# A change to a kernel

A Trainium2 kernel in Tile for eight cores. Each change is traced through the code before it is run; then its result is given, and at the end why.

## The inputs

From the reference program:

~~~python
D_MODEL = 1024
BATCH = 1
SEQ = 2048
DEPTH = 1
CHUNK = 64
Q_BLOCK = 128
EPS = 1e-6
FOX_HEADS = 8
FOX_HD = 64
FOX_W = FOX_HEADS * FOX_HD
MLA_HEADS = 8
MLA_NOPE = 64
MLA_ROPE = 32
MLA_V = 64
Q_LORA = 256
KV_LORA = 128
ROPE_THETA = 10000.0
MLA_W = MLA_HEADS * MLA_V
MIX_W = FOX_W + MLA_W
IN_SIZES = (FOX_W, FOX_W, FOX_W, FOX_HEADS, Q_LORA, KV_LORA, MLA_ROPE)
IN_COLS = int(sum(IN_SIZES))
IN_SPLITS = [int(s) for s in np.cumsum(IN_SIZES)[:-1]]
D_FF = 4 * D_MODEL
kernel_name = "hymba_fox_mla_sqrelu_block"
_drawn_inputs = setup_float32
def setup_float32(seed: int = 0) -> dict:
    key = jax.random.key(0)
    ks = jax.random.split(key, 16)
    L = DEPTH
    def w(k, shape, fan_in):
        return jax.random.normal(k, shape, jnp.float32) * fan_in ** -0.5
    def gain(k, shape):
        return 1.0 + 0.05 * jax.random.normal(k, shape, jnp.float32)
    return {
        "x": jax.random.normal(ks[0], (BATCH, SEQ, D_MODEL), jnp.float32),
        "g_mix": gain(ks[1], (L, D_MODEL)),
        "w_in": w(ks[2], (L, D_MODEL, IN_COLS), D_MODEL),
        "b_f": 3.0 + 0.5 * jax.random.normal(ks[3], (L, FOX_HEADS), jnp.float32),
        "g_q": gain(ks[4], (L, Q_LORA)),
        "w_q_up": w(ks[5], (L, Q_LORA, MLA_HEADS * (MLA_NOPE + MLA_ROPE)), Q_LORA),
        "g_kv": gain(ks[6], (L, KV_LORA)),
        "w_kv_up": w(ks[7], (L, KV_LORA, MLA_HEADS * (MLA_NOPE + MLA_V)), KV_LORA),
        "w_o": w(ks[8], (L, MIX_W, D_MODEL), MIX_W),
        "g_mlp": gain(ks[9], (L, D_MODEL)),
        "w_ff1": w(ks[10], (L, D_MODEL, D_FF), D_MODEL),
        "w_ff2": w(ks[11], (L, D_FF, D_MODEL), D_FF),
        "g_final": gain(ks[12], (D_MODEL,)),
    }
def setup_float32(seed=0):
    import zlib
    import numpy as np
    out = dict(_drawn_inputs(seed))
    spreads = {}
    factors = {'g_mix': 2.825, 'g_q': 8.0, 'g_kv': 8.0, 'g_mlp': 4.827}
    for name, (base, spread) in spreads.items():
        noise = np.random.default_rng([zlib.crc32(name.encode()), seed]).standard_normal(out[name].shape)
        drawn = base * np.exp(spread * noise) if base else spread * noise
        out[name] = __import__('jax').numpy.asarray(drawn.astype(out[name].dtype))
    for name, factor in factors.items():
        out[name] = (out[name] * factor).astype(out[name].dtype)
    return out
def setup_inputs():
    return {k: jnp.asarray(v).astype(jnp.bfloat16) for k, v in setup_float32(0).items()}
~~~

## The kernel

This version passes the check below.

~~~python
from contextlib import ExitStack
import numpy as np
import concourse.bass as bass
from concourse import mybir
from concourse.replica_groups import get_cc_xor_peer_info
F32 = mybir.dt.float32
F16 = mybir.dt.float16
BF = mybir.dt.bfloat16
ALU = mybir.AluOpType
ACT = mybir.ActivationFunctionType
AX = mybir.AxisListType
GROUPS = [list(range(8))]
def input_shard_spec():
    return {}
def _consts():
    pos = np.arange(2048, dtype=np.float32)
    inv = (np.float32(10000.0) ** (-np.arange(16, dtype=np.float32) / np.float32(16))).astype(np.float32)
    ang = (pos[:, None] * inv[None, :]).astype(np.float32)
    cos, sin = np.cos(ang).astype(np.float32), np.sin(ang).astype(np.float32)
    c32 = np.concatenate([cos, cos], axis=1).T
    s32 = np.concatenate([sin, sin], axis=1).T
    csT = np.stack([np.tile(c32, (4, 1)), np.tile(s32, (4, 1))], axis=1).reshape(128, 4096)
    csR = np.concatenate([cos, cos, -sin, sin], axis=1).copy()
    ident = np.eye(128, dtype=np.float32)
    q = np.arange(128)[:, None]
    k = np.arange(128)[None, :]
    mf = np.where(k > q, -1e30, 0.0).astype(np.float32)
    mm = np.where((k // 64) > (q // 64), -1e30, 0.0).astype(np.float32)
    big = np.concatenate([ident, mf, mm], axis=1)
    a = np.arange(16) % 2 * 8 + np.arange(16) // 2
    U = (a[:, None] < a[None, :]).astype(np.float32)
    augf = np.zeros((33, 8, 2, 2, 128), np.float32)
    augf[0, :, 0], augf[1, :, 0] = -64.0, -1.0
    augf[2, :, 1], augf[3, :, 1] = 64.0, 1.0
    augf[32, :, 1] = -1.0
    augm = np.zeros((2, 8, 2, 2, 128), np.float32)
    augm[0, :, 1] = -1.0
    augm[1, :, 0, :, 0:64] = 1.0
    augm[1, :, 1, :, 64:128] = -60000.0
    augf, augm = (a.transpose(0, 2, 1, 3, 4) for a in (augf, augm))
    return csT, csR, big, U, augf.reshape(33, 4096), augm.reshape(2, 4096)
def kernel(tc, ins, outs):
    nc = tc.nc
    out = outs[0]
    csT, csR, big_np, U_np, augf_np, augm_np = _consts()
    with ExitStack() as es:
        def sb(name, bufs=1, **kw):
            return es.enter_context(tc.sbuf_pool(name=name, bufs=bufs, **kw))
        main = sb("main")
        qkp = tc.sbuf_pool(name="qk", bufs=1, side="right")
        qk = qkp.__enter__()
        ps = {
            n: es.enter_context(tc.psum_pool(name=f"ps_{n}", bufs=k)) for n, k in (("s", 2), ("g", 2), ("a", 2), ("m", 1), ("f", 1))
        }
        PE, POOL, DVE, ACTE = (getattr(mybir.EngineType, n) for n in ("PE", "Pool", "DVE", "Activation"))
        def pt(n, shape=(128, 512), dt=F32):
            return ps[n].tile(list(shape), dt, name=n)
        turn = [0]
        def pany():
            turn[0] += 1
            return pt("sga"[turn[0] % 3])
        qkf = qk.tile([128, 2, 8, 2, 128], F16, name="QKF")
        qkm = qk.tile([128, 2, 8, 2, 128], F16, name="QKM")
        QKF, QKM = (a[:].rearrange("p w r t i -> p r w t i") for a in (qkf, qkm))
        VALL = qk.tile([128, 8, 2, 2, 65], F16, name="VALL")
        FALL = main.tile([16, 128], F32, name="FALL")
        OTA = main.tile([128, 8, 128], F16, name="OTA")
        OTB = main.tile([128, 8, 128], F16, name="OTB")
        OT = [OTA, OTB]
        YA = nc.dram_tensor("ya", [8, 128, 1024], BF)
        ccs = ExitStack()
        cc = ccs.enter_context(
            tc.collective(
                replica_groups=GROUPS,
                sems=9,
                shared_outs=[qkf[0:64], qkm[0:96], VALL[:], FALL[:], OTA[:], OTB[:], YA[:, :, :]],
            )
        )
        def after(ins, dep):
            if dep is not None:
                tc.add_manual_dep(
                    ins.ins, dep.ins.name,
                    mybir.DependencyInfo(mybir.DependencyClass.Sync, mybir.DependencyReason.DATA), reason="paced load",
                )
        d_big = nc.inline_tensor(big_np.astype(mybir.dt.np(BF)), name="cbig")
        d_U = nc.inline_tensor(U_np, name="cU")
        d_csT = nc.inline_tensor(csT, name="ccsT")
        d_csR = nc.inline_tensor(csR, name="ccsR")
        d_augf = nc.inline_tensor(augf_np.astype(np.float16), name="caugf")
        d_augm = nc.inline_tensor(augm_np.astype(np.float16), name="caugm")
        p1 = tc.sbuf_pool(name="p1", bufs=1, side="right")
        p1c = p1.__enter__()
        bigc = main.tile([128, 384], BF, name="bigc")
        win = p1c.tile([128, 8, 1960], BF, name="win")
        win_d = ins["w_in"][0].rearrange("(k p) c -> p k c", p=128)
        xs = [main.tile([128, 1024], BF, name=f"x{t}") for t in range(2)]
        gall = p1c.tile([19, 128], BF, name="gall")
        warm = p1c.tile([128, 512], BF, name="warm")
        nc.vector.memset(warm[:], 0.0)
        nc.vector.memset(qkf[96:128], 0.0)
        nc.vector.memset(qkm[96:128], 0.0)
        pid = nc.scalar.partition_id()
        for t in range(2):
            nc.scalar.dma_start(out=xs[t][:], in_=ins["x"][0, bass.ds(pid * 128 + t * 1024, 128), :])
        nc.sync.dma_start(out=bigc[:], in_=d_big[:, :])
        nc.sync.dma_start(out=gall[0:8], in_=ins["g_mix"][0].rearrange("(k p) -> k p", p=128))
        nc.sync.dma_start(out=gall[8:10], in_=ins["g_q"][0].rearrange("(k p) -> k p", p=128))
        nc.sync.dma_start(out=gall[10:11], in_=ins["g_kv"][0].rearrange("(k p) -> k p", p=128))
        nc.sync.dma_start(out=gall[11:19], in_=ins["g_mlp"][0].rearrange("(k p) -> k p", p=128))
        nc.sync.dma_start(out=win[:, :, 1536:1960], in_=win_d[:, :, 1536:1960])
        csr = main.tile([128, 2, 64], F32, name="csr")
        cst = p1c.tile([128, 2, 2, 128], F32, name="cst")
        bf_ = main.tile([8, 1], F32, name="bf")
        bfh = main.tile([8, 1], BF, name="bfh")
        U = main.tile([16, 16], F32, name="U")
        gfin = main.tile([128, 1024], BF, name="gfin")
        pid_g = nc.gpsimd.partition_id()
        nc.gpsimd.dma_start(out=csr[:], in_=d_csR[:, :].rearrange("(t r) c -> r t c", t=2)[bass.ds(pid_g * 128, 128), :, :])
        nc.sync.dma_start(out=bfh[:], in_=ins["b_f"][0].rearrange("(k p) -> k p", p=1))
        for lo in (0, 256, 512, 768):
            nc.sync.dma_start(out=win[:, :, lo:lo + 256], in_=win_d[:, :, lo:lo + 256])
        nc.gpsimd.dma_start(
            out=cst[:].rearrange("p w t i -> p (w t) i"),
            in_=d_csT[:, :].rearrange("c (w r) -> c w r", w=4)[:, :, bass.ds(pid_g * 128, 128)],
        )
        wqr = p1c.tile([128, 2, 8, 96], BF, name="wqr")
        wkr = p1c.tile([128, 8, 2, 64], BF, name="wkr")
        wqn = p1c.tile([128, 2, 512], BF, name="wqn")
        wqp = p1c.tile([128, 2, 2, 256], BF, name="wqp")
        wkv = p1c.tile([128, 2, 8, 64], BF, name="wkv")
        nc.sync.dma_start(
            out=wqr[:].rearrange("p k h c -> p k (h c)"), in_=ins["w_q_up"][0].rearrange("(k p) c -> p k c", p=128)
        )
        nc.sync.dma_start(out=wkr[:].rearrange("p h w d -> p (h w d)"), in_=ins["w_kv_up"][0])
        nc.sync.dma_start(out=U[:], in_=d_U[:, :])
        nc.sync.dma_start(out=qkf[64:97].rearrange("p w r t i -> p (w r t i)"), in_=d_augf[:, :])
        for n, row in enumerate((96, 127)):
            nc.sync.dma_start(out=qkm[row:row + 1].rearrange("p w r t i -> p (w r t i)"), in_=d_augm[n:n + 1, :])
        nc.sync.dma_start(out=win[:, :, 1024:1536], in_=win_d[:, :, 1024:1536])
        idb = bigc[:, 0:128]
        maskf = bigc[:, 128:256]
        maskm = bigc[:, 256:384]
        id16 = main.tile([128, 128], F16, name="id16")
        gT = main.tile([128, 19], F32, name="gT")
        gm, glat, gml = gT[:, 0:8], gT[:, 8:11], gT[:, 11:19]
        mhalf = main.tile([128, 2], F32, name="mhalf")
        ones16 = main.tile([16, 128], F32, name="ones16")
        sV = p1c.tile([128, 8, 2, 2, 65], F16, name="sV")
        wA = sb("wA")
        wo = wA.tile([128, 8, 1024], BF, name="wo")
        W1 = [wA.tile([128, 8, 1024], BF, name=f"W1_{c}") for c in range(3)]
        junk = p1c.tile([128, 1024], BF, name="junk")
        def rms(ss, n):
            r = main.tile([128, n], F32, name="rstd", bufs=4)
            nc.gpsimd.tensor_scalar(out=r[:], in0=ss[:], scalar1=1e-6, scalar2=None, op0=ALU.add)
            nc.gpsimd.tensor_tensor(out=r[:], in0=r[:], in1=mhalf[:, 0:n], op=ALU.pow)
            return r
        front = ExitStack()
        front.enter_context(tc.manual_schedule(engines={PE, POOL, DVE, ACTE}))
        wp = pt("a")
        for i in range(10):
            nc.tensor.matmul(wp[:], warm[:, 0:128], warm[:], start=True, stop=True)
        nc.gpsimd.memset(mhalf[:], -0.5)
        nc.gpsimd.memset(ones16[:], 1.0)
        nc.gpsimd.memset(sV[:, :, :, :, 64:65], 1.0)
        nc.vector.tensor_copy(id16[:], idb)
        nc.scalar.preload_act_table_set("natural_log_exp_and_others")
        hT = p1c.tile([128, 8, 2, 128], F16, name="hT")
        gp = pt("m", (128, 19), BF)
        nc.tensor.transpose(gp[:], gall[:], bigc[0:19, 0:19])
        for i in range(2):
            nc.tensor.matmul(wp[:], warm[:, 0:128], warm[:], start=True, stop=True)
        for t in range(2):
            ss = main.tile([128, 1], F32, name="ss", bufs=4)
            nc.scalar.activation(junk[:], xs[t][:], ACT.Square, scale=1.0 / 32, accum_out=ss[:])
            r = rms(ss, 1)
            dr = p1c.tile([128, 128], F16, name="dr", bufs=2)
            nc.vector.tensor_scalar(out=dr[:], in0=idb, scalar1=r[:, 0:1], scalar2=None, op0=ALU.mult)
            if t == 0:
                nc.vector.tensor_copy(gT[:], gp[:])
            for e in range(2):
                tp = pt("sg"[e], (128, 4, 128))
                for k in range(4):
                    nc.tensor.matmul(
                        tp[:, k, :], xs[t][:, (e * 4 + k) * 128:(e * 4 + k + 1) * 128], dr[:], start=True, stop=True
                    )
                nc.vector.tensor_tensor(
                    out=hT[:, e * 4:e * 4 + 4, t, :], in0=tp[:],
                    in1=gm[:, e * 4:e * 4 + 4].unsqueeze(2).to_broadcast([128, 4, 128]), op=ALU.mult,
                )
        def hTk(k):
            return hT[:, k].rearrange("p t i -> p (t i)")
        latT = p1c.tile([128, 3, 2, 128], F16, name="latT")
        krT = p1c.tile([128, 2, 128], F16, name="krT")
        z = p1c.tile([8, 256], F32, name="z")
        lns = []
        def latents(t):
            pl = pt("a")
            for k in range(8):
                nc.tensor.matmul(pl[:, 0:424], hT[:, k, t, :], win[:, k, 1536:1960], start=(k == 0), stop=(k == 7))
            ss = main.tile([128, 2], F32, name="ss2", bufs=2)
            nc.scalar.activation(junk[:, 0:256], pl[:, 8:264], ACT.Square, scale=1.0 / 16, accum_out=ss[:, 0:1])
            nc.scalar.activation(
                junk[:, 256:384], pl[:, 264:392], ACT.Square, scale=float(128 ** -0.5), accum_out=ss[:, 1:2]
            )
            r = rms(ss, 2)
            ln = p1c.tile([128, 424], F16, name="ln", bufs=2)
            t1 = p1c.tile([128, 32], F32, name="t1", bufs=2)
            t2 = p1c.tile([128, 32], F32, name="t2", bufs=2)
            nc.vector.tensor_copy(ln[:, 416:424], pl[:, 0:8])
            nc.vector.tensor_tensor(out=t1[:], in0=pl[:, 392:424], in1=csr[:, t, 0:32], op=ALU.mult)
            nc.vector.tensor_tensor(out=t2[:, 0:16], in0=pl[:, 408:424], in1=csr[:, t, 32:48], op=ALU.mult)
            nc.vector.tensor_tensor(out=t2[:, 16:32], in0=pl[:, 392:408], in1=csr[:, t, 48:64], op=ALU.mult)
            nc.vector.tensor_tensor(out=ln[:, 384:416], in0=t1[:], in1=t2[:], op=ALU.add)
            nc.vector.tensor_scalar(out=ln[:, 0:256], in0=pl[:, 8:264], scalar1=r[:, 0:1], scalar2=None, op0=ALU.mult)
            nc.vector.tensor_scalar(out=ln[:, 256:384], in0=pl[:, 264:392], scalar1=r[:, 1:2], scalar2=None, op0=ALU.mult)
            lns.append(ln)
        def latents_T(t):
            ln = lns[t]
            tp = pt("f", (128, 4, 128), F16)
            nc.tensor.transpose(tp[0:40, 3, :], ln[:, 384:424], id16[:])
            for k in range(3):
                nc.tensor.transpose(tp[:, k, :], ln[:, k * 128:(k + 1) * 128], id16[:])
            nc.vector.tensor_scalar(
                out=z[:, t * 128:(t + 1) * 128], in0=tp[32:40, 3, :], scalar1=bf_[:, 0:1], scalar2=None, op0=ALU.add
            )
            nc.vector.tensor_copy(krT[64:96, t, :], tp[0:32, 3, :])
            nc.vector.tensor_tensor(
                out=latT[:, :, t, :], in0=tp[:, 0:3, :], in1=glat.unsqueeze(2).to_broadcast([128, 3, 128]), op=ALU.mult
            )
        def latk(k):
            return latT[:, k].rearrange("p t i -> p (t i)")
        sF = p1c.tile([64, 8, 512], F16, name="sF")
        def foxqk(w, cp):
            pq = pany()
            for j in range(2):
                lo = w * 512 + (cp * 2 + j) * 128
                for k in range(8):
                    nc.tensor.matmul(
                        pq[:, j * 256:(j + 1) * 256], win[:, k, lo:lo + 128], hTk(k), start=(k == 0), stop=(k == 7)
                    )
            pv = pq[:].rearrange("p (j f) -> p j f", j=2)
            dst = sF[:, cp * 4:cp * 4 + 4, w * 256:(w + 1) * 256].rearrange("p (j e) f -> p j e f", e=2)
            nc.scalar.copy(dst[:, :, 0, :], pv[0:64])
            nc.vector.tensor_copy(dst[:, :, 1, :], pv[64:128])
        def send_qk(dst, rows, src, w, sem):
            inc = cc.remote_dma_broadcast_einops(
                dst[0:rows, w].rearrange("p r t i -> p r (t i)"), src[0:rows, :, w * 256:(w + 1) * 256],
                remote_sem=cc.sems[sem], rearrange="R p S f -> S p R f",
            )
            cc.wait_inc(cc.sems[sem], inc, acquire=[dst[0:rows, w]])
        def tok(b):
            return b % 8, b // 8
        SC = (0.125, float(96 ** -0.5))
        order = [(0, 0), (0, 1), (0, 2), (0, 3), (0, 4), (0, 5), (1, 0), (1, 1), (1, 2), (1, 3), (0, 6), (1, 4), (0, 7),
                 (1, 5), (1, 6), (1, 7)]
        order += [(hd, b) for b in range(8, 16) for hd in range(2)]
        m16s, mxs, PTs, avs, o_sb = {}, {}, {}, {}, {}
        def s_unit(i, c):
            hd, b = order[i]
            QK = QKF if hd == 0 else QKM
            K = 128 if hd == 0 else 127
            R, t = tok(b)
            q = QK[0:K, R, 0, t, :]
            nch = b // 4 + 1
            if c == 0:
                m16s[i] = main.tile([128, 1], F16, name="m16", bufs=8)
                if nch > 1:
                    mxs[i] = main.tile([128, 4], F32, name="mx", bufs=8)
            n = min(4, b + 1 - c * 4)
            Rc, tc_ = tok(c * 4)
            s = pt("s")
            last = c == nch - 1
            if hd == 0:
                nc.tensor.matmul(
                    s[:, 0:n * 128], q, QK[0:K, Rc:Rc + n, 1, tc_, :], start=True, stop=not last, skip_group_check=True
                )
                if last:
                    nc.tensor.matmul(
                        s[:, (n - 1) * 128:n * 128], idb, maskf, start=False, stop=True, skip_group_check=True
                    )
            else:
                m = n - 1 if last else n
                if m:
                    nc.tensor.matmul(s[:, 0:m * 128], q, QK[0:K, Rc:Rc + m, 1, tc_, :], start=True, stop=True)
                if last:
                    nc.tensor.matmul(
                        s[:, m * 128:n * 128], QK[:, R, 0, t, :], QK[:, R, 1, t, :], start=True, stop=True
                    )
            dst = m16s[i][:, 0:1] if nch == 1 else mxs[i][:, c:c + 1]
            nc.vector.tensor_reduce(out=dst, in_=s[:, 0:n * 128], axis=AX.X, op=ALU.max)
            if last and nch > 1:
                nc.vector.tensor_reduce(out=m16s[i][:, 0:1], in_=mxs[i][:, 0:nch], axis=AX.X, op=ALU.max)
        units = [(i, g) for i, (hd, b) in enumerate(order) for g in range(b // 4 + 1)]
        first = {}
        for u, (i, g) in enumerate(units):
            first.setdefault(i, u)
        latents(0)
        latents(1)
        nc.vector.tensor_copy(bf_[:], bfh[:])
        foxqk(0, 0)
        latents_T(0)
        for k in range(2):
            pr = wqp[:, k].rearrange("p w (h c) -> p w h c", c=32)
            nc.vector.tensor_copy(pr[:, 0], wqr[:, k, :, 64:96])
            nc.vector.tensor_scalar(
                out=pr[:, 1, :, 0:16], in0=wqr[:, k, :, 80:96], scalar1=-1.0, scalar2=None, op0=ALU.mult
            )
            nc.vector.tensor_copy(pr[:, 1, :, 16:32], wqr[:, k, :, 64:80])
        foxqk(0, 1)
        latents_T(1)
        az = p1c.tile([8, 256], F32, name="az")
        lf = p1c.tile([8, 256], F32, name="lf")
        nc.vector.scalar_tensor_tensor(out=az[:], in0=z[:], scalar=-1.0, in1=z[:], op0=ALU.mult, op1=ALU.max)
        nc.scalar.activation(az[:], az[:], ACT.Exp, scale=-1.0)
        nc.scalar.activation(az[:], az[:], ACT.Ln, bias=1.0)
        nc.vector.scalar_tensor_tensor(out=lf[:], in0=z[:], scalar=0.0, in1=az[:], op0=ALU.min, op1=ALU.subtract)
        inc = cc.remote_dma_broadcast_einops(
            FALL[:], lf[:], remote_sem=cc.sems[0], rearrange="R S (t i) -> S (R t) i", sizes={"t": 2}
        )
        cc.wait_inc(cc.sems[0], inc, acquire=[FALL[:]])
        sM = p1c.tile([128, 8, 512], F16, name="sM")
        nc.gpsimd.tensor_copy(
            sM[64:96, :, 256:512], krT[64:96].rearrange("p t i -> p (t i)").unsqueeze(1).to_broadcast([32, 8, 256])
        )
        send_qk(qkf, 64, sF, 0, 1)
        foxqk(1, 0)
        for k in range(2):
            nc.scalar.copy(wqn[:, k].rearrange("p (h c) -> p h c", c=64), wqr[:, k, :, 0:64])
        foxqk(1, 1)
        nc.scalar.copy(wkv[:, 1], wkr[:, :, 1])
        nc.scalar.copy(wkv[:, 0], wkr[:, :, 0])
        send_qk(qkf, 64, sF, 1, 7)
        cs = main.tile([16, 128], F32, name="cs")
        nc.vector.tensor_tensor_scan(
            out=cs[:], data0=ones16[:], data1=FALL[:], initial=0.0, op0=ALU.mult, op1=ALU.add
        )
        def forget_rows():
            po = pt("m", (128, 1))
            nc.tensor.matmul(po[0:16, :], U[:], cs[:, 127:128], start=True, stop=True)
            off = main.tile([16, 1], F32, name="off")
            nc.vector.tensor_copy(off[:], po[0:16, :])
            nc.vector.tensor_scalar(out=cs[:], in0=cs[:], scalar1=off[:, 0:1], scalar2=8.0, op0=ALU.add, op1=ALU.mult)
            cp_ = main.tile([16, 2, 128], F16, name="cp")
            nc.vector.tensor_scalar(out=cp_[:, 0, :], in0=cs[:], scalar1=1.0 / 64, scalar2=None, op0=ALU.mult)
            nc.vector.scalar_tensor_tensor(
                out=cp_[:, 1, :], in0=cp_[:, 0, :], scalar=-64.0, in1=cs[:], op0=ALU.mult, op1=ALU.add
            )
            for w in range(2):
                for row, side in ((64 + w, 1), (66 + w, 0)):
                    nc.sync.dma_start(
                        out=qkf[row:row + 1, side].rearrange("p r t i -> p (r t) i"),
                        in_=cp_[:, w, :],
                    )
        forget_rows()
        for c in range(2):
            pq = pany()
            for w in range(2):
                for k in range(2):
                    nc.tensor.matmul(
                        pq[:, w * 256:(w + 1) * 256], wqp[:, k, w, c * 128:(c + 1) * 128], latk(k),
                        start=(k == 0), stop=(k == 1),
                    )
            tab = p1c.tile([128, 2, 256], F32, name="tab", bufs=2)
            nc.vector.tensor_tensor(
                out=tab[:], in0=pq[:].rearrange("p (w f) -> p w f", w=2), in1=cst[:].rearrange("p w t i -> p w (t i)"),
                op=ALU.mult,
            )
            qr = p1c.tile([128, 256], F16, name="qr", bufs=2)
            nc.vector.tensor_tensor(out=qr[:], in0=tab[:, 0], in1=tab[:, 1], op=ALU.add)
            for j in range(4):
                nc.vector.tensor_copy(sM[64:96, c * 4 + j, 0:256], qr[j * 32:(j + 1) * 32])
        for src in range(2):
            if src == 1:
                send_qk(qkm, 96, sM, 0, 2)
            for cp in range(2):
                pk = pany()
                for j in range(2):
                    c = cp * 2 + j
                    o = pk[:, j * 256:(j + 1) * 256]
                    if src == 0:
                        for k in range(2):
                            nc.tensor.matmul(o, wqn[:, k, c * 128:(c + 1) * 128], latk(k), start=(k == 0), stop=(k == 1))
                    else:
                        wk = wkv[:, 0, c * 2:c * 2 + 2].rearrange("p h d -> p (h d)")
                        nc.tensor.matmul(o, wk, latk(2), start=True, stop=True)
                pv = pk[:].rearrange("p (j f) -> p j f", j=2)
                dst = sM[0:64, cp * 4:cp * 4 + 4, src * 256:(src + 1) * 256].rearrange("p (j e) f -> p j e f", e=2)
                nc.scalar.copy(dst[:, :, 0, :], pv[0:64])
                if cp == 0 and src == 0:
                    nc.scalar.copy(dst[:, :, 1, :], pv[64:128])
                else:
                    nc.vector.tensor_copy(dst[:, :, 1, :], pv[64:128])
        send_qk(qkm, 96, sM, 1, 8)
        for t in range(2):
            pv = pany()
            for k in range(8):
                nc.tensor.matmul(pv[:], hT[:, k, t, :], win[:, k, 1024:1536], start=(k == 0), stop=(k == 7))
            nc.scalar.copy(sV[:, :, 0, t, 0:64], pv[:].rearrange("p (h d) -> p h d", d=64))
            pv = pany()
            nc.tensor.matmul(pv[:], latT[:, 2, t, :], wkv[:, 1].rearrange("p h d -> p (h d)"), start=True, stop=True)
            nc.scalar.copy(sV[:, :, 1, t, 0:64], pv[:].rearrange("p (h d) -> p h d", d=64))
        inc = cc.remote_dma_broadcast_einops(
            VALL[:].rearrange("p r w t i -> p r (w t i)"),
            sV[:].rearrange("p r w t i -> p r (w t i)"),
            remote_sem=cc.sems[3],
            rearrange="R p S f -> S p R f",
        )
        cc.wait_inc(cc.sems[3], inc, acquire=[VALL[:]])
        front.close()
        p1.__exit__(None, None, None)
        wB = sb("wB", reuse_waits="tile")
        W1.append(wB.tile([128, 8, 1024], BF, name="W1_3"))
        W2 = [wB.tile([128, 8, 1024], BF, name=f"W2_{c}") for c in range(3)]
        gate = main.tile([1, 8], F16, name="gate")
        paced = [nc.gpsimd.tensor_copy(gate[:], VALL[0:1, 0, 0, 0, 0:8])] * 3
        def load(o, i):
            dma = nc.sync.dma_start(out=o, in_=i)
            after(dma, paced[-3])
            paced.append(dma)
        wo_d = ins["w_o"][0].rearrange("(a r d) c -> a d r c", a=2, d=64)
        w1_d = ins["w_ff1"][0].rearrange("(k p) f -> p k f", p=128)
        w2_d = ins["w_ff2"][0].rearrange("(k p) c -> p k c", p=128)
        for a in range(2):
            for r in range(0, 8, 4):
                load(wo[a * 64:(a + 1) * 64, r:r + 4], wo_d[a, :, r:r + 4])
        for c in range(4):
            for k in range(0, 8, 2):
                load(W1[c][:, k:k + 2], w1_d[:, k:k + 2, c * 1024:(c + 1) * 1024])
        for c in range(3):
            for k in range(0, 8, 2):
                load(W2[c][:, k:k + 2], w2_d[:, c * 8 + k:c * 8 + k + 2, :])
        load(gfin[:], ins["g_final"][:].partition_broadcast(128))
        att = sb("att", reuse_waits="tile")
        sO = [att.tile([128, 8, 128], F16, name=f"sO{t}") for t in range(2)]
        x1 = [att.tile([128, 1024], F32, name=f"x1_{t}") for t in range(2)]
        def m_unit(i):
            hd, b = order[i]
            R, t = tok(b)
            tp = pt("m", (1, 128), F16)
            nc.tensor.transpose(tp[:], m16s[i][:], id16[:])
            nc.scalar.copy((QKF if hd == 0 else QKM)[96:97, R, 0, t, :], tp[:])
        def g_unit(i, g):
            hd, b = order[i]
            QK = QKF if hd == 0 else QKM
            R, t = tok(b)
            K = 128 if hd == 0 else 127
            q = QK[0:K, R, 0, t, :]
            n = min(4, b + 1 - g * 4)
            big = pt("g")
            for j in range(n):
                kb = g * 4 + j
                Rj, tj = tok(kb)
                o = big[:, j * 128:(j + 1) * 128]
                diag = kb == b
                if diag and hd == 1:
                    nc.tensor.matmul(o, QK[:, R, 1, t, :], QK[:, R, 0, t, :], start=True, stop=True)
                else:
                    nc.tensor.matmul(o, QK[0:K, Rj, 1, tj, :], q, start=True, stop=not diag)
                    if diag:
                        nc.tensor.matmul(o, maskf, idb, start=False, stop=True)
            PT = PTs[i, g] = qk.tile([128, 512], BF, name="PT", bufs=6)
            nc.scalar.activation(PT[:, 0:n * 128], big[:, 0:n * 128], ACT.Exp, scale=SC[hd])
        def a_unit(i, g):
            hd, b = order[i]
            R, t = tok(b)
            n = min(4, b + 1 - g * 4)
            if g == 0:
                avs[i] = pt("a", (128, 65))
            av = avs[i]
            PT = PTs.pop((i, g))
            for j in range(n):
                kb = g * 4 + j
                Rj, tj = tok(kb)
                nc.tensor.matmul(
                    av[:], PT[:, j * 128:(j + 1) * 128], VALL[:, Rj, hd, tj, :], start=(kb == 0), stop=(kb == b)
                )
            if g * 4 + n == b + 1:
                rec = att.tile([128, 1], F32, name="rec", bufs=4)
                nc.vector.reciprocal(rec[:], av[:, 64:65])
                if b not in o_sb:
                    o_sb[b] = att.tile([128, 128], F16, name="o", bufs=8)
                nc.vector.tensor_scalar(
                    out=o_sb[b][:, hd * 64:(hd + 1) * 64], in0=av[:, 0:64], scalar1=rec[:, 0:1], scalar2=None, op0=ALU.mult
                )
        def o_unit(b0):
            tp = pt("f", (128, 4, 128), F16)
            for j in range(4):
                nc.tensor.transpose(tp[:, j, :], o_sb[b0 + j][:], id16[:])
            R, t = tok(b0)
            nc.scalar.copy(sO[t][:, R:R + 4, :], tp[:])
        u2 = att.tile([128, 32, 128], BF, name="u2")
        def exchange_o(t):
            inc = cc.remote_dma_broadcast_einops(
                OT[t][:], sO[t][:], remote_sem=cc.sems[4 + t], rearrange="R p S f -> S p R f"
            )
            cc.wait_inc(cc.sems[4 + t], inc, acquire=[OT[t][:]])
        h2T = [att.tile([128, 8, 128], F16, name=f"h2T{t}") for t in range(2)]
        jk = att.tile([128, 1024], BF, name="jk")
        def proj_o(t, c):
            p = pt("s" if t else "f")
            for r in range(8):
                nc.tensor.matmul(p[:], OT[t][:, r, :], wo[:, r, c * 512:(c + 1) * 512], start=(r == 0), stop=(r == 7))
            nc.vector.tensor_tensor(
                out=x1[t][:, c * 512:(c + 1) * 512], in0=p[:], in1=xs[t][:, c * 512:(c + 1) * 512], op=ALU.add
            )
            if c == 0:
                return
            ss = main.tile([128, 1], F32, name="ss", bufs=4)
            nc.scalar.activation(jk[:], x1[t][:], ACT.Square, scale=1.0 / 32, accum_out=ss[:])
            r = rms(ss, 1)
            h2[t] = att.tile([128, 1024], F16, name="h2", bufs=1)
            (nc.vector if t else nc.gpsimd).tensor_scalar(out=h2[t][:], in0=x1[t][:], scalar1=r[:, 0:1], scalar2=None, op0=ALU.mult)
        h2 = {}
        def h2_T(t):
            tp = pt("f", (128, 8, 128), F16)
            for k in range(8):
                nc.tensor.transpose(tp[:, k, :], h2[t][:, k * 128:(k + 1) * 128], id16[:])
            nc.vector.tensor_tensor(
                out=h2T[t][:], in0=tp[:], in1=gml.unsqueeze(2).to_broadcast([128, 8, 128]), op=ALU.mult
            )
        def ff1(t, f0, n, p):
            for j in range(n):
                f = f0 + j
                for k in range(8):
                    nc.tensor.matmul(
                        p[:, j * 128:(j + 1) * 128], W1[f // 8][:, k, (f % 8) * 128:(f % 8 + 1) * 128], h2T[t][:, k, :],
                        start=(k == 0), stop=(k == 7),
                    )
            r = att.tile([128, 512], F16, name="r", bufs=2)
            nc.scalar.activation(r[:, 0:n * 128], p[:, 0:n * 128], ACT.Relu)
            nc.gpsimd.tensor_tensor(
                out=u2[:, f0:f0 + n, :].rearrange("p a b -> p (a b)"), in0=r[:, 0:n * 128], in1=r[:, 0:n * 128],
                op=ALU.mult,
            )
        def ff2_new(t):
            return dict(ss=main.tile([128, 4], F32, name="ssf", bufs=2), xg=att.tile([128, 1024], F32, name="xg"), n=0)
        def ff2(p, lo, w, f0=0, f1=32):
            for f in range(f0, f1):
                nc.tensor.matmul(
                    p[:, 0:w], u2[:, f, :], W2[f // 8][:, f % 8, lo:lo + w], start=(f == 0), stop=(f == 31),
                    skip_group_check=True,
                )
        def ff2_out(t, p, lo, w, st):
            xc = x1[t][:, lo:lo + w]
            nc.vector.tensor_tensor(out=xc, in0=p[:, 0:w], in1=xc, op=ALU.add)
            n = st["n"]
            nc.scalar.activation(jk[:, 0:w], xc, ACT.Square, scale=1.0 / 32, accum_out=st["ss"][:, n:n + 1])
            st["n"] = n + 1
            if lo + w < 1024:
                nc.vector.tensor_tensor(out=st["xg"][:, lo:lo + w], in0=xc, in1=gfin[:, lo:lo + w], op=ALU.mult)
            else:
                st["last"] = lo
        def finish(t, st):
            ss = main.tile([128, 1], F32, name="ss", bufs=4)
            nc.vector.tensor_reduce(out=ss[:], in_=st["ss"][:, 0:st["n"]], axis=AX.X, op=ALU.add)
            r = rms(ss, 1)
            y = att.tile([128, 1024], BF, name="y", bufs=1)
            lo = st["last"]
            nc.scalar.mul(y[:, 0:256], st["xg"][:, 0:256], r[:, 0:1])
            nc.vector.tensor_scalar(
                out=y[:, 256:lo], in0=st["xg"][:, 256:lo], scalar1=r[:, 0:1], scalar2=None, op0=ALU.mult
            )
            nc.vector.scalar_tensor_tensor(
                out=y[:, lo:], in0=x1[t][:, lo:], scalar=r[:, 0:1], in1=gfin[:, lo:], op0=ALU.mult, op1=ALU.mult
            )
            rows = out[0, t * 1024:(t + 1) * 1024, :].rearrange("(r p) f -> p r f", p=128)
            if t == 0:
                inc = cc.remote_dma_broadcast_einops(
                    YA[:, :, :].rearrange("r p f -> p r f"), y[:], remote_sem=cc.sems[6], repeat="R p f -> S p R f"
                )
                cc.wait_inc(cc.sems[6], inc, acquire=[YA[:, :, :]])
                nc.sync.dma_start(out=rows.rearrange("p r f -> r p f"), in_=YA[:, :, :])
                return
            nc.sync.dma_start(out=rows[:, 0, :], in_=y[:])
            got = W1[0]
            near, far = range(1, 4), range(4, 8)
            for arm in tc.SwitchCoreId([POOL]):
                rank = arm.logical % 8
                routes = {
                    r: get_cc_xor_peer_info(arm.logical - rank + r, r, node_id_4=arm.node_id_4) for r in range(1, 8)
                }
                if rank:
                    to = routes[rank]
                    c2.remote_dma(
                        got[:, rank, :], y[:], remote_sem=c2.sems[0 if rank in near else 1], pid=to.peer_pid,
                        routing_id=to.peer_routing_id, dma_engine_mask=to.peer_dma_mask,
                    )
                else:
                    c2.wait_entry_barrier(synchronizes=[got[:]])
                    for n, rs in enumerate((near, far)):
                        c2.wait_inc(
                            c2.sems[n], sum(bin(routes[r].peer_dma_mask).count("1") for r in rs),
                            acquire=[got[:, rs[0]:rs[-1] + 1, :]],
                        )
            for rs in (near, far):
                nc.sync.dma_start(out=rows[:, rs[0]:rs[-1] + 1, :], in_=got[:, rs[0]:rs[-1] + 1, :])
        back = ExitStack()
        back.enter_context(tc.manual_schedule(engines={PE}))
        LEAD, MLEAD, LAG = 7, 2, 2
        n_s = n_m = 0
        fill = {}
        def at(u, what):
            fill.setdefault(u, []).append(what)
        def send_a():
            o_unit(4)
            exchange_o(0)
        at(20, lambda: o_unit(0))
        at(28, send_a)
        at(34, lambda: proj_o(0, 0))
        at(36, lambda: proj_o(0, 1))
        at(43, lambda: h2_T(0))
        for n in range(16):
            at(46 + 2 * n, lambda n=n: ff1(0, 2 * n, 2, pt("f")))
        at(59, lambda: o_unit(8))
        for u in range(len(units) + LAG):
            while n_s < len(units) and n_s <= u + min(LEAD, 2 + u):
                s_unit(*units[n_s])
                n_s += 1
            while n_m < len(order) and first[n_m] <= u + min(MLEAD, u):
                m_unit(n_m)
                n_m += 1
            if u < len(units):
                g_unit(*units[u])
            if u >= LAG:
                i, g = units[u - LAG]
                a_unit(i, g)
                b = order[i][1]
            for what in fill.pop(u, ()):
                what()
        for u in sorted(fill):
            for what in fill[u]:
                what()
        o_unit(12)
        exchange_o(1)
        qkp.__exit__(None, None, None)
        late = sb("late", side="right", reuse_waits="tile")
        W2.append(late.tile([128, 8, 1024], BF, name="W2_3"))
        for k in range(0, 8, 2):
            load(W2[3][:, k:k + 2], w2_d[:, 24 + k:24 + k + 2, :])
        st0 = ff2_new(0)
        pa, pb = pt("g"), pt("a")
        ff2(pa, 0, 512, 0, 24)
        proj_o(1, 0)
        proj_o(1, 1)
        ff2(pb, 512, 512, 0, 24)
        h2_T(1)
        ff2(pa, 0, 512, 24, 32)
        ff2_out(0, pa, 0, 512, st0)
        ff2(pb, 512, 512, 24, 32)
        ff2_out(0, pb, 512, 512, st0)
        finish(0, st0)
        for f0 in range(0, 32, 4):
            ff1(1, f0, 4, pany())
        ccs.close()
        with tc.collective(replica_groups=GROUPS, sems=2, shared_outs=[W1[0][:]]) as c2:
            st1 = ff2_new(1)
            for lo, w in ((0, 512), (512, 256), (768, 256)):
                p = pany()
                ff2(p, lo, w)
                ff2_out(1, p, lo, w, st1)
            finish(1, st1)
        back.close()
~~~

## The check

Each version is built for the chip and then run in the instruction-level simulator with its race detector on. The run must end, and the outputs must be finite and agree with the reference within bounds. A version can fail by a data race, a semaphore race, a deadlock, NaN or inf, wrong values, a read of memory that it has not written, or a refusal by the build. The simulator fills memory that was never written with NaN and refuses most reads of bytes that still belong to an earlier tile. Tile gives a tile its slot at its first write; tiles of one tag take their slots in the order in which the code first writes them, while other ready work may be reordered; a deadlock over slots is found when the kernel is built.

## Change 1, to the kernel above

~~~diff
--- before.py
+++ after.py
@@ -9,6 +9,7 @@
 ALU = mybir.AluOpType
 ACT = mybir.ActivationFunctionType
 AX = mybir.AxisListType
+SAFE = 1e-30
 GROUPS = [list(range(8))]
 def input_shard_spec():
     return {}
@@ -108,11 +109,11 @@
         nc.sync.dma_start(out=gall[10:11], in_=ins["g_kv"][0].rearrange("(k p) -> k p", p=128))
         nc.sync.dma_start(out=gall[11:19], in_=ins["g_mlp"][0].rearrange("(k p) -> k p", p=128))
         nc.sync.dma_start(out=win[:, :, 1536:1960], in_=win_d[:, :, 1536:1960])
-        csr = main.tile([128, 2, 64], F32, name="csr")
+        csr = p1c.tile([128, 2, 64], F32, name="csr")
         cst = p1c.tile([128, 2, 2, 128], F32, name="cst")
         bf_ = main.tile([8, 1], F32, name="bf")
         bfh = main.tile([8, 1], BF, name="bfh")
-        U = main.tile([16, 16], F32, name="U")
+        U = p1c.tile([16, 16], F32, name="U")
         gfin = main.tile([128, 1024], BF, name="gfin")
         pid_g = nc.gpsimd.partition_id()
         nc.gpsimd.dma_start(out=csr[:], in_=d_csR[:, :].rearrange("(t r) c -> r t c", t=2)[bass.ds(pid_g * 128, 128), :, :])
@@ -144,7 +145,7 @@
         gT = main.tile([128, 19], F32, name="gT")
         gm, glat, gml = gT[:, 0:8], gT[:, 8:11], gT[:, 11:19]
         mhalf = main.tile([128, 2], F32, name="mhalf")
-        ones16 = main.tile([16, 128], F32, name="ones16")
+        ones16 = p1c.tile([16, 128], F32, name="ones16")
         sV = p1c.tile([128, 8, 2, 2, 65], F16, name="sV")
         wA = sb("wA")
         wo = wA.tile([128, 8, 1024], BF, name="wo")
@@ -252,11 +253,10 @@
         def tok(b):
             return b % 8, b // 8
         SC = (0.125, float(96 ** -0.5))
-        order = [(0, 0), (0, 1), (0, 2), (0, 3), (0, 4), (0, 5), (1, 0), (1, 1), (1, 2), (1, 3), (0, 6), (1, 4), (0, 7),
-                 (1, 5), (1, 6), (1, 7)]
+        order = [(hd, b) for hd in range(2) for b in range(8)]
         order += [(hd, b) for b in range(8, 16) for hd in range(2)]
         m16s, mxs, PTs, avs, o_sb = {}, {}, {}, {}, {}
-        def s_unit(i, c):
+        def s_unit(i, c, redo=False):
             hd, b = order[i]
             QK = QKF if hd == 0 else QKM
             K = 128 if hd == 0 else 127
@@ -264,9 +264,9 @@
             q = QK[0:K, R, 0, t, :]
             nch = b // 4 + 1
             if c == 0:
-                m16s[i] = main.tile([128, 1], F16, name="m16", bufs=8)
+                m16s[i] = main.tile([128, 1], F16, name="m16r" if redo else "m16", bufs=2 if redo else 8)
                 if nch > 1:
-                    mxs[i] = main.tile([128, 4], F32, name="mx", bufs=8)
+                    mxs[i] = main.tile([128, 4], F32, name="mxr" if redo else "mx", bufs=2 if redo else 8)
             n = min(4, b + 1 - c * 4)
             Rc, tc_ = tok(c * 4)
             s = pt("s")
@@ -291,6 +291,30 @@
             nc.vector.tensor_reduce(out=dst, in_=s[:, 0:n * 128], axis=AX.X, op=ALU.max)
             if last and nch > 1:
                 nc.vector.tensor_reduce(out=m16s[i][:, 0:1], in_=mxs[i][:, 0:nch], axis=AX.X, op=ALU.max)
+        near = {}
+        def near_scores(b0):
+            m = near[b0] = main.tile([128, 4], F16, name="near", bufs=2)
+            for e in range(2):
+                s = pt("s")
+                for j in range(2):
+                    b = b0 + e * 2 + j
+                    R, t = tok(b)
+                    q = QKF[:, R, 0, t, :]
+                    Rp, tp = tok(max(b - 1, 0))
+                    for n, (Rk, tk, diag) in enumerate(((Rp, tp, b == 0), (R, t, True))):
+                        o = s[:, j * 256 + n * 128:j * 256 + n * 128 + 128]
+                        nc.tensor.matmul(o, q, QKF[:, Rk, 1, tk, :], start=True, stop=not diag, skip_group_check=True)
+                        if diag:
+                            nc.tensor.matmul(o, idb, maskf, start=False, stop=True, skip_group_check=True)
+                nc.vector.tensor_reduce(
+                    out=m[:, e * 2:e * 2 + 2], in_=s[:].rearrange("p (j k) -> p j k", j=2), axis=AX.X, op=ALU.max
+                )
+        def near_rows(b0):
+            R0, t = tok(b0)
+            tp = pt("m", (1, 4, 128), F16)
+            for j in range(4):
+                nc.tensor.transpose(tp[:, j, :], near[b0][:, j:j + 1], id16[:])
+            nc.vector.tensor_copy(QKF[96:97, R0:R0 + 4, 0, t, :], tp[:])
         units = [(i, g) for i, (hd, b) in enumerate(order) for g in range(b // 4 + 1)]
         first = {}
         for u, (i, g) in enumerate(units):
@@ -331,7 +355,7 @@
         nc.scalar.copy(wkv[:, 1], wkr[:, :, 1])
         nc.scalar.copy(wkv[:, 0], wkr[:, :, 0])
         send_qk(qkf, 64, sF, 1, 7)
-        cs = main.tile([16, 128], F32, name="cs")
+        cs = p1c.tile([16, 128], F32, name="cs")
         nc.vector.tensor_tensor_scan(
             out=cs[:], data0=ones16[:], data1=FALL[:], initial=0.0, op0=ALU.mult, op1=ALU.add
         )
@@ -341,7 +365,7 @@
             off = main.tile([16, 1], F32, name="off")
             nc.vector.tensor_copy(off[:], po[0:16, :])
             nc.vector.tensor_scalar(out=cs[:], in0=cs[:], scalar1=off[:, 0:1], scalar2=8.0, op0=ALU.add, op1=ALU.mult)
-            cp_ = main.tile([16, 2, 128], F16, name="cp")
+            cp_ = p1c.tile([16, 2, 128], F16, name="cp")
             nc.vector.tensor_scalar(out=cp_[:, 0, :], in0=cs[:], scalar1=1.0 / 64, scalar2=None, op0=ALU.mult)
             nc.vector.scalar_tensor_tensor(
                 out=cp_[:, 1, :], in0=cp_[:, 0, :], scalar=-64.0, in1=cs[:], op0=ALU.mult, op1=ALU.add
@@ -433,6 +457,12 @@
         load(gfin[:], ins["g_final"][:].partition_broadcast(128))
         att = sb("att", reuse_waits="tile")
         sO = [att.tile([128, 8, 128], F16, name=f"sO{t}") for t in range(2)]
+        recs = att.tile([128, 16], F32, name="recs")
+        one = att.tile([128, 1], F16, name="one")
+        nsafe = att.tile([1, 2], mybir.dt.int32, name="nsafe")
+        nc.gpsimd.memset(one[:], 1.0)
+        h2T = [att.tile([128, 8, 128], F16, name=f"h2T{t}") for t in range(2)]
+        jk = att.tile([128, 1024], BF, name="jk")
         x1 = [att.tile([128, 1024], F32, name=f"x1_{t}") for t in range(2)]
         def m_unit(i):
             hd, b = order[i]
@@ -440,14 +470,14 @@
             tp = pt("m", (1, 128), F16)
             nc.tensor.transpose(tp[:], m16s[i][:], id16[:])
             nc.scalar.copy((QKF if hd == 0 else QKM)[96:97, R, 0, t, :], tp[:])
-        def g_unit(i, g):
+        def g_unit(i, g, redo=False):
             hd, b = order[i]
             QK = QKF if hd == 0 else QKM
             R, t = tok(b)
             K = 128 if hd == 0 else 127
             q = QK[0:K, R, 0, t, :]
             n = min(4, b + 1 - g * 4)
-            big = pt("g")
+            big = pt("s" if redo else "g")
             for j in range(n):
                 kb = g * 4 + j
                 Rj, tj = tok(kb)
@@ -459,14 +489,14 @@
                     nc.tensor.matmul(o, QK[0:K, Rj, 1, tj, :], q, start=True, stop=not diag)
                     if diag:
                         nc.tensor.matmul(o, maskf, idb, start=False, stop=True)
-            PT = PTs[i, g] = qk.tile([128, 512], BF, name="PT", bufs=6)
+            PT = PTs[i, g] = jk if redo else qk.tile([128, 512], BF, name="PT", bufs=6)
             nc.scalar.activation(PT[:, 0:n * 128], big[:, 0:n * 128], ACT.Exp, scale=SC[hd])
-        def a_unit(i, g):
+        def a_unit(i, g, redo=False):
             hd, b = order[i]
             R, t = tok(b)
             n = min(4, b + 1 - g * 4)
             if g == 0:
-                avs[i] = pt("a", (128, 65))
+                avs[i] = pt("f" if redo else "a", (128, 65))
             av = avs[i]
             PT = PTs.pop((i, g))
             for j in range(n):
@@ -476,27 +506,47 @@
                     av[:], PT[:, j * 128:(j + 1) * 128], VALL[:, Rj, hd, tj, :], start=(kb == 0), stop=(kb == b)
                 )
             if g * 4 + n == b + 1:
-                rec = att.tile([128, 1], F32, name="rec", bufs=4)
-                nc.vector.reciprocal(rec[:], av[:, 64:65])
+                rec = att.tile([128, 1], F32, name="rec", bufs=4)[:] if hd else recs[:, b:b + 1]
+                nc.vector.reciprocal(rec, av[:, 64:65])
                 if b not in o_sb:
-                    o_sb[b] = att.tile([128, 128], F16, name="o", bufs=8)
+                    o_sb[b] = att.tile([128, 128], F16, name="o", bufs=12)
                 nc.vector.tensor_scalar(
-                    out=o_sb[b][:, hd * 64:(hd + 1) * 64], in0=av[:, 0:64], scalar1=rec[:, 0:1], scalar2=None, op0=ALU.mult
-                )
+                    out=o_sb[b][:, hd * 64:(hd + 1) * 64], in0=av[:, 0:64], scalar1=rec, scalar2=None, op0=ALU.mult
+                )
+        def check(t):
+            low = att.tile([128, 1], F32, name="low", bufs=2)
+            ok = att.tile([128, 1], F16, name="ok", bufs=2)
+            nc.vector.tensor_reduce(out=low[:], in_=recs[:, t * 8:t * 8 + 8], axis=AX.X, op=ALU.min)
+            nc.vector.tensor_scalar(out=ok[:], in0=low[:], scalar1=SAFE, scalar2=None, op0=ALU.is_ge)
+            return ok
+        def count(t, ok):
+            p = pt("m", (1, 1))
+            nc.tensor.matmul(p[:], ok[:], one[:], start=True, stop=True)
+            nc.vector.tensor_copy(nsafe[:, t:t + 1], p[:])
+        def guard(t):
+            v = nc.values_load(nsafe[0:1, t:t + 1], engines=[PE, ACTE, DVE])
+            with tc.If(v < 128):
+                nc.vector.memset(QKF[96:97, :, 0, t, :], 0.0)
+                for b in range(t * 8, t * 8 + 8):
+                    i = order.index((0, b))
+                    for c in range(b // 4 + 1):
+                        s_unit(i, c, True)
+                    m_unit(i)
+                    for g in range(b // 4 + 1):
+                        g_unit(i, g, True)
+                        a_unit(i, g, True)
         def o_unit(b0):
             tp = pt("f", (128, 4, 128), F16)
             for j in range(4):
                 nc.tensor.transpose(tp[:, j, :], o_sb[b0 + j][:], id16[:])
             R, t = tok(b0)
-            nc.scalar.copy(sO[t][:, R:R + 4, :], tp[:])
+            nc.vector.tensor_copy(sO[t][:, R:R + 4, :], tp[:])
         u2 = att.tile([128, 32, 128], BF, name="u2")
         def exchange_o(t):
             inc = cc.remote_dma_broadcast_einops(
                 OT[t][:], sO[t][:], remote_sem=cc.sems[4 + t], rearrange="R p S f -> S p R f"
             )
             cc.wait_inc(cc.sems[4 + t], inc, acquire=[OT[t][:]])
-        h2T = [att.tile([128, 8, 128], F16, name=f"h2T{t}") for t in range(2)]
-        jk = att.tile([128, 1024], BF, name="jk")
         def proj_o(t, c):
             p = pt("s" if t else "f")
             for r in range(8):
@@ -510,7 +560,7 @@
             nc.scalar.activation(jk[:], x1[t][:], ACT.Square, scale=1.0 / 32, accum_out=ss[:])
             r = rms(ss, 1)
             h2[t] = att.tile([128, 1024], F16, name="h2", bufs=1)
-            (nc.vector if t else nc.gpsimd).tensor_scalar(out=h2[t][:], in0=x1[t][:], scalar1=r[:, 0:1], scalar2=None, op0=ALU.mult)
+            nc.vector.tensor_scalar(out=h2[t][:], in0=x1[t][:], scalar1=r[:, 0:1], scalar2=None, op0=ALU.mult)
         h2 = {}
         def h2_T(t):
             tp = pt("f", (128, 8, 128), F16)
@@ -528,7 +578,12 @@
                         start=(k == 0), stop=(k == 7),
                     )
             r = att.tile([128, 512], F16, name="r", bufs=2)
-            nc.scalar.activation(r[:, 0:n * 128], p[:, 0:n * 128], ACT.Relu)
+            if t == 0 and f0 % 4 == 0:
+                nc.vector.tensor_scalar(
+                    out=r[:, 0:n * 128], in0=p[:, 0:n * 128], scalar1=0.0, scalar2=None, op0=ALU.max
+                )
+            else:
+                nc.scalar.activation(r[:, 0:n * 128], p[:, 0:n * 128], ACT.Relu)
             nc.gpsimd.tensor_tensor(
                 out=u2[:, f0:f0 + n, :].rearrange("p a b -> p (a b)"), in0=r[:, 0:n * 128], in1=r[:, 0:n * 128],
                 op=ALU.mult,
@@ -598,39 +653,55 @@
         back = ExitStack()
         back.enter_context(tc.manual_schedule(engines={PE}))
         LEAD, MLEAD, LAG = 7, 2, 2
-        n_s = n_m = 0
         fill = {}
         def at(u, what):
             fill.setdefault(u, []).append(what)
+        oks = {}
+        def do_check(t):
+            oks[t] = check(t)
         def send_a():
+            o_unit(0)
             o_unit(4)
             exchange_o(0)
-        at(20, lambda: o_unit(0))
-        at(28, send_a)
-        at(34, lambda: proj_o(0, 0))
-        at(36, lambda: proj_o(0, 1))
-        at(43, lambda: h2_T(0))
-        for n in range(16):
-            at(46 + 2 * n, lambda n=n: ff1(0, 2 * n, 2, pt("f")))
-        at(59, lambda: o_unit(8))
+        su = [u for u in range(len(units)) if order[units[u][0]][0]]
+        mi = [i for i in range(len(order)) if order[i][0]]
+        at(0, lambda: near_scores(4))
+        at(1, lambda: near_rows(4))
+        at(12, lambda: near_scores(8))
+        at(14, lambda: near_rows(8))
+        at(24, lambda: near_scores(12))
+        at(26, lambda: near_rows(12))
+        at(11 + LAG, lambda: do_check(0))
+        at(13 + LAG, lambda: count(0, oks[0]))
+        at(19 + LAG, lambda: guard(0))
+        at(24 + LAG, send_a)
+        at(36, lambda: proj_o(0, 0))
+        at(38, lambda: proj_o(0, 1))
+        at(45, lambda: h2_T(0))
+        for n in range(14):
+            at(48 + 2 * n, lambda n=n: ff1(0, 2 * n, 2, pt("f")))
+        at(75 + LAG, lambda: do_check(1))
+        near_scores(0)
+        near_rows(0)
         for u in range(len(units) + LAG):
-            while n_s < len(units) and n_s <= u + min(LEAD, 2 + u):
-                s_unit(*units[n_s])
-                n_s += 1
-            while n_m < len(order) and first[n_m] <= u + min(MLEAD, u):
-                m_unit(n_m)
-                n_m += 1
+            while su and su[0] <= u + LEAD:
+                s_unit(*units[su.pop(0)])
+            while mi and first[mi[0]] <= u + MLEAD:
+                m_unit(mi.pop(0))
             if u < len(units):
                 g_unit(*units[u])
             if u >= LAG:
-                i, g = units[u - LAG]
-                a_unit(i, g)
-                b = order[i][1]
+                a_unit(*units[u - LAG])
             for what in fill.pop(u, ()):
                 what()
         for u in sorted(fill):
             for what in fill[u]:
                 what()
+        count(1, oks[1])
+        ff1(0, 28, 2, pt("f"))
+        ff1(0, 30, 2, pt("f"))
+        guard(1)
+        o_unit(8)
         o_unit(12)
         exchange_o(1)
         qkp.__exit__(None, None, None)
~~~

### Trace

1. The hunks in order.
- `SAFE = 1e-30`: a new constant.
- `csr`, `U`, `ones16`, `cs` and `cp_` move from `main` to `p1c`.
- `order` becomes fox blocks 0 to 7, then MLA blocks 0 to 7, then the old interleaving.
- `s_unit`, `g_unit` and `a_unit` gain `redo`, with tags `m16r` and `mxr`, PSUM tags `s` and `f`, and `jk` as PT.
- `near_scores` and `near_rows` are new: tile `near`, PSUM `s` and `m`, row 96 of `QKF`.
- `recs`, `one` and `nsafe` are new in `att`. `h2T` and `jk` are created earlier. `o` gets 12 slots.
- `check`, `count` and `guard` are new, with a runtime `tc.If`.
- The copy in `o_unit`, the `h2` scaling and some of the Relus move to VectorE.
- The `fill` table is rewritten, and the last two `ff1` calls and `guard(1)` follow the loop.

2. Moved tiles. `p1c` opens before each new `p1c.tile` call. `csr` is read only in `latents`, `U` and `cp_` in `forget_rows`, and `ones16` in the scan. All are traced before `p1.__exit__`. Could `wB` overwrite `cp_` while its row DMAs still read it? Those DMAs are tracked accessors of `cp_`, and `wB` has `reuse_waits="tile"`, so the new writer waits for them.

3. Space in the back half, bytes per partition.
- Before: `main` about 15040, `qk` 26688 (8192+8192+4160+6144), `wA` 65536, `wB` 65536.
- `att` before is 39040 (sO 4096, x1 8192, rec 128, o 2048, u2 8192, h2T 4096, jk 2048, h2 2048, r 2048, xg 4096, y 2048).
- Change: `main` loses 512+64+512+512+512 = 2112 and gains 192 for `near`, `m16r` and `mxr`. `att` gains 1024 for four `o` slots and about 256 for `recs`, `one`, `nsafe`, `low` and `ok`.
- Net is −640, giving about 211200. It fits.
- The front sums to about 193 KB and grows by only 192 bytes.

4. Units under the new order. Fox blocks 0 to 3 take u=0..3 and blocks 4 to 7 take u=4..11. MLA blocks 0 to 7 take 12..23. Blocks 8 to 11 take 24..47 and blocks 12 to 15 take 48..79, so there are 80 units. Fox block 15 is 72..75.

5. Is row 96 of the fox queries set before `g_unit` uses it? `near_rows(0)` precedes the loop. `near_rows(4)` runs at u=1 against first use at 4, `near_rows(8)` at 14 against 24, and `near_rows(12)` at 26 against 48. `tok(4)=(4,0)`, `tok(8)=(0,1)` and `tok(12)=(4,1)` give four consecutive R in each call, so `R0:R0 + 4` is right.

6. What does `near_scores` read in row 96? The `augf` load puts 0 on the query side and −1 on the key side, and rows 97..127 were zeroed. Each group is processed before its own row is written, so the maxima are unshifted. `near` is [128,4], with both halves written through `e * 2:e * 2 + 2`; its input view is [128,2,256].

7. Do the PSUM groups in one `s` bank disturb each other? The Trainium skill's PSUM page says a `first_mm` clears bits over the whole bank. Here each diagonal score is followed at once by its `maskf` matmul on the same 128 columns, so those bits are set when the mask adds. Earlier columns are complete, and clearing bits keeps their data. For b=0 both column groups are the masked diagonal, which is harmless.

8. Operands. VectorE reads one PSUM tensor and writes F16 to SBUF in `near_scores`, as the existing `m16` reduction does. `near_rows` transposes four [128,1] columns into 256-byte runs; each has an even count on a 4-byte boundary, so the transpose pairing rule holds. The copy from partition 0 to partition 96 has the same placement as `m_unit`, on VectorE. `count` makes a [1,1] product and converts it to int32 in SBUF.

9. Are the values still right? Row 96 is subtracted from every key of a query, so it cancels in the division whatever its rounding. Overflow is the risk. With `g_mix` scaled by 2.825, q and k have deviation near 2.8, and scaled scores about 8. The near maximum ranges over 129 to 256 keys for b≥1, typically about 20, and the forget sum lowers older keys. Exceeding the near maximum by 69 (the log of 1e30) is far off. For block 0 all allowed keys are in the diagonal block, so the maximum is exact. The near sum is at least about 1, so no division by zero arises, and `recs` stays well above `SAFE`.

10. MLA lookahead. `su` holds only hd=1 units, starting at 12. At u=5, unit 12 gets its scores; at u=10, its `m_unit`. A four-chunk row with first=f gets its `m_unit` at u=f−2, and by then scores up to f+5 have been traced, so all four chunks are done. At most about five `m16` tiles are live against 8 slots.

11. `check(0)` is at u=13. `a_unit` for unit 11 is traced earlier in that trip, so `recs[:, 0:8]` is complete. `count(0)` is at 15 and `guard(0)` at 21. `check(1)` is at 77, after the `a_unit` for unit 75. `count(1)` and `guard(1)` follow the loop. `nsafe[:, t]` is written before `values_load`.

12. `send_a` is at u=26; unit 23's `a_unit` ran at 25, so blocks 0..7 are complete in both heads. At that point 8 `o` tiles are live. Block 8's first write comes at u=28, and blocks 8 to 11 have the other four slots. Blocks 12 to 15 reuse slots released by `o_unit(0)` and `o_unit(4)`. The second half stays at 8 live tiles until `o_unit(8)` and `o_unit(12)`. No cycle.

13. Could the guarded body block on slots? It uses `s`, `m`, `f`, `m16r`, `mxr` and `jk`. At `guard(0)` no `f` tile is in use across it, and `s` and `m` tiles have their reductions and copies already traced. In the body, `s_unit` reduces at once, and `g_unit` and `a_unit` alternate, so one `jk` suffices; `f` holds a single accumulation. An `av` of the main stream lives in `a`, which the body does not take. The body's instructions are on PE, ScalarE and VectorE, exactly the engines given to `values_load`. How the builder treats the `If` inside manual PE order and the collective scope is not shown, and no printed line contradicts it.

14. Is the redo logic sound if taken? It zeroes row 96 for the half, recomputes the exact maximum, and rewrites `recs` and `o_sb`. Main-stream fox units of that half are finished, so none sees the zeroed row. With this data the count is 128 and the branch is skipped.

15. FF timing. `ff1(0, 2n)` for n=0..13 covers f=0..27, and the two calls after the loop cover 28..31, before `ff2` reads `u2`. `proj_o(0, ·)` at 36 and 38, then `h2_T(0)` at 45, follow the exchange. `f` has one slot, with each consumer traced before the next writer. The VectorE `max` with 0 equals Relu. `near` in `finish` is a local name and does not disturb the dictionary.

16. Weighing: no order, slot, space or value fault follows from the printed lines. The riskiest new access is the approximate row 96 feeding Exp, closed by the cancellation in the division and by near maxima that `near_rows` writes before each `g_unit`. The residual risk is the builder's handling of the runtime `If`. The forecast is a pass.

Verdict before the run: it passes the check (chance of passing: 72 in 100).

### Result

The version passed the check.

## Why change 1 passed

A near version deadlocked:

~~~text
concourse.bass_interp.DeadlockException: Deadlock detected!
Tile PT_1038 (needed by I-1024, BassTileConditionalBlock from kernel.py::522) is waiting for a slot of tag 'PT' (without tag= or offset=, a tile's tag is its name) of pool 'qk' (bufs=6); only 2 of that tag's slots are held (by PT_1001, PT_1013), but this control-flow block can't start until as many are free as its body uses.
If the tiles on a line above must be live at the same time, raise bufs= for their tag or give some of them another tag.
Core 0, ins I-1466, InstMatmult from kernel.py::536 deadlocked waiting for instruction I-1043, InstTensorScalarPtr from kernel.py::507 to complete in instruction I-1466
[cut]
~~~

From that version to this one (the hunks that bear on the fault; 11 others are left out):

~~~diff
--- before.py
+++ after.py
@@ -265,7 +265,7 @@
             nch = b // 4 + 1
             if c == 0:
-                m16s[i] = main.tile([128, 1], F16, name="m16", bufs=8)
+                m16s[i] = main.tile([128, 1], F16, name="m16r" if redo else "m16", bufs=2 if redo else 8)
                 if nch > 1:
-                    mxs[i] = main.tile([128, 4], F32, name="mx", bufs=8)
+                    mxs[i] = main.tile([128, 4], F32, name="mxr" if redo else "mx", bufs=2 if redo else 8)
             n = min(4, b + 1 - c * 4)
             Rc, tc_ = tok(c * 4)
@@ -454,8 +458,10 @@
         att = sb("att", reuse_waits="tile")
         sO = [att.tile([128, 8, 128], F16, name=f"sO{t}") for t in range(2)]
-        recs = att.tile([128, 32], F32, name="recs")
+        recs = att.tile([128, 16], F32, name="recs")
         one = att.tile([128, 1], F16, name="one")
         nsafe = att.tile([1, 2], mybir.dt.int32, name="nsafe")
         nc.gpsimd.memset(one[:], 1.0)
+        h2T = [att.tile([128, 8, 128], F16, name=f"h2T{t}") for t in range(2)]
+        jk = att.tile([128, 1024], BF, name="jk")
         x1 = [att.tile([128, 1024], F32, name=f"x1_{t}") for t in range(2)]
         def m_unit(i):
@@ -472,5 +478,5 @@
             q = QK[0:K, R, 0, t, :]
             n = min(4, b + 1 - g * 4)
-            big = pt("g")
+            big = pt("s" if redo else "g")
             for j in range(n):
                 kb = g * 4 + j
@@ -484,12 +490,12 @@
                     if diag:
                         nc.tensor.matmul(o, maskf, idb, start=False, stop=True)
-            PT = PTs[i, g] = qk.tile([128, 512], BF, name="PT", bufs=6)
+            PT = PTs[i, g] = jk if redo else qk.tile([128, 512], BF, name="PT", bufs=6)
             nc.scalar.activation(PT[:, 0:n * 128], big[:, 0:n * 128], ACT.Exp, scale=SC[hd])
-        def a_unit(i, g):
+        def a_unit(i, g, redo=False):
             hd, b = order[i]
             R, t = tok(b)
             n = min(4, b + 1 - g * 4)
             if g == 0:
-                avs[i] = pt("a", (128, 65))
+                avs[i] = pt("f" if redo else "a", (128, 65))
             av = avs[i]
             PT = PTs.pop((i, g))
@@ -522,13 +528,12 @@
             with tc.If(v < 128):
                 nc.vector.memset(QKF[96:97, :, 0, t, :], 0.0)
-                nc.vector.memset(QKM[96:97, :, 0, t, :], 0.0)
-                for i in range(t * 16, t * 16 + 16):
-                    nch = order[i][1] // 4 + 1
-                    for c in range(nch):
-                        s_unit(i, c)
+                for b in range(t * 8, t * 8 + 8):
+                    i = order.index((0, b))
+                    for c in range(b // 4 + 1):
+                        s_unit(i, c, True)
                     m_unit(i)
-                    for g in range(nch):
-                        g_unit(i, g)
-                        a_unit(i, g)
+                    for g in range(b // 4 + 1):
+                        g_unit(i, g, True)
+                        a_unit(i, g, True)
         def o_unit(b0):
             tp = pt("f", (128, 4, 128), F16)
@@ -658,23 +661,32 @@
             oks[t] = check(t)
         def send_a():
-            guard(0)
             o_unit(0)
             o_unit(4)
             exchange_o(0)
-        for n, (hd, b0) in enumerate(((0, 4), (1, 0), (1, 4), (0, 8), (1, 8), (0, 12), (1, 12))):
-            u = first[order.index((hd, b0))]
-            at(max(0, u - 6), lambda hd=hd, b0=b0: d_scores(hd, b0))
-            at(max(1, u - 3), lambda hd=hd, b0=b0: d_rows(hd, b0))
-        at(23 + LAG, lambda: do_check(0))
-        at(25 + LAG, lambda: count(0, oks[0]))
-        at(28 + LAG, send_a)
-        at(40, lambda: proj_o(0, 0))
-        at(42, lambda: proj_o(0, 1))
-        at(48, lambda: h2_T(0))
+        su = [u for u in range(len(units)) if order[units[u][0]][0]]
+        mi = [i for i in range(len(order)) if order[i][0]]
+        at(0, lambda: near_scores(4))
+        at(1, lambda: near_rows(4))
+        at(12, lambda: near_scores(8))
+        at(14, lambda: near_rows(8))
+        at(24, lambda: near_scores(12))
+        at(26, lambda: near_rows(12))
+        at(11 + LAG, lambda: do_check(0))
+        at(13 + LAG, lambda: count(0, oks[0]))
+        at(19 + LAG, lambda: guard(0))
+        at(24 + LAG, send_a)
+        at(36, lambda: proj_o(0, 0))
+        at(38, lambda: proj_o(0, 1))
+        at(45, lambda: h2_T(0))
         for n in range(14):
-            at(50 + 2 * n, lambda n=n: ff1(0, 2 * n, 2, pt("f")))
-        d_scores(0, 0)
-        d_rows(0, 0)
+            at(48 + 2 * n, lambda n=n: ff1(0, 2 * n, 2, pt("f")))
+        at(75 + LAG, lambda: do_check(1))
+        near_scores(0)
+        near_rows(0)
         for u in range(len(units) + LAG):
+            while su and su[0] <= u + LEAD:
+                s_unit(*units[su.pop(0)])
+            while mi and first[mi[0]] <= u + MLEAD:
+                m_unit(mi.pop(0))
             if u < len(units):
                 g_unit(*units[u])
~~~

The place where it could most easily have broken is the conditional block in `guard(0)`. It is traced right after `a_unit(*units[u - LAG])` with `LAG` 2, so two units already have their Exp output in `PT` while their matmuls with `VALL` are still to come on PE.

The near version's message gives the deciding rule: a control-flow block cannot start until as many slots of a tag are free as its body newly takes. There the body called `g_unit(i, g)`, which took tag `PT` with `bufs=6`. Its `guard(0)` repeated 24 units, so all six slots were wanted, while `PT_1001` and `PT_1013` held two. Likely the readers that would free them stand after the block in the manual PE order, so block and readers wait on each other.

In this version `PT = PTs[i, g] = jk if redo else qk.tile([128, 512], BF, name="PT", bufs=6)` takes no `PT` slot in the body. In the body `m16r` and `mxr` also replace `m16` and `mx`; of `mx`, MLA block 8 holds a slot at u=21. Its scores go to `pt("s" if redo else "g")` and its accumulator to `pt("f" if redo else "a", (128, 65))`, although at u=21 no `g` or `a` tile has a reader still to come. At that point `s`, `m` and `f` tiles have all their readers traced earlier.

On a chip. No chip run of this version is shown, and a pass in the simulator leaves that open.

The trace in hindsight. The forecast was right. Step 13 decided it: it lists the body's tags, notes that `jk` serves as PT and that the main accumulator stays in `a`. It did not state that the block waits beforehand for all the slots its body newly takes, nor that units 20 and 21 hold two `PT` slots at u=21; its conclusion survives both.

Recounted: 211840 bytes before, net −640, 80 units, fox block 15 at 72 to 75.

The pass settles the doubt about building the `If` inside manual PE order and the collective scope. Step 14's count of 128, and the skipped branch, were estimated from the score spread. No printed run shows which way the branch went, so the redo values remain not run as far as is shown.

To carry over. When a runtime conditional is put in the middle of a software pipeline, check for each tag its body allocates how many slots are held by tiles whose readers come after the block. The body needs the slots it newly takes free before it starts, so raise `bufs`, or give it separate tags or a fixed tile.
